# A change to a kernel

A Trainium2 kernel in Tile. Each change is traced through the code before it is run; then its result is given, and at the end why.

## The inputs

From the reference program:

~~~python
D_MODEL = 1024
BATCH = 1
SEQ = 2048
DEPTH = 1
GRID_W = 64
CTX_LEN = 256
N_HEADS_A = 8
HEAD_DIM_A = 128
WIDTH_A = N_HEADS_A * HEAD_DIM_A
QKV_CONV = 3
CHUNK = 64
WIDTH_B = 1024
N_GROUPS_B = 8
CONV_B = 3
N_DIR = 2
SPLIT_SIZES = (3 * WIDTH_A, WIDTH_A, 2 * N_DIR * N_HEADS_A, WIDTH_B, WIDTH_B, WIDTH_B, WIDTH_B, D_MODEL, D_MODEL)
IN_COLS = sum(SPLIT_SIZES)
DN_ALPHA = (2.0 * DEPTH) ** 0.25
DN_BETA = (8.0 * DEPTH) ** -0.25
LN_EPS = 1e-5
RMS_EPS = 1e-6
L2_EPS = 1e-6
kernel_name = "hybrid_gdn_shortconv_dit_block"
_first_inputs = setup_inputs
_drawn_inputs = setup_inputs
def setup_inputs(seed: int = 0) -> dict:
    key = jax.random.key(seed)
    ks = jax.random.split(key, 20)
    f32 = jnp.float32
    nrm = lambda k, shape, s: jax.random.normal(k, shape, f32) * s
    dt = jnp.exp(jax.random.uniform(ks[9], (DEPTH, N_DIR, N_HEADS_A), f32, np.log(1e-3), np.log(1e-1)))
    return {
        "x": nrm(ks[0], (BATCH, SEQ, D_MODEL), 1.0),
        "c": nrm(ks[1], (BATCH, D_MODEL), 1.0),
        "ctx": nrm(ks[2], (BATCH, CTX_LEN, D_MODEL), 1.0),
        "c_ctx": nrm(ks[3], (D_MODEL,), 1.0),
        "w_mod": nrm(ks[4], (DEPTH, D_MODEL, 3 * D_MODEL), 0.5 * D_MODEL ** -0.5),
        "b_mod": nrm(ks[5], (DEPTH, 3 * D_MODEL), 0.01),
        "w_in": nrm(ks[6], (DEPTH, D_MODEL, IN_COLS), D_MODEL ** -0.5),
        "b_in": nrm(ks[7], (DEPTH, IN_COLS), 0.01),
        "conv_qkv_w": nrm(ks[8], (DEPTH, QKV_CONV, 3 * WIDTH_A), QKV_CONV ** -0.5),
        "a_log": jnp.log(jax.random.uniform(ks[10], (DEPTH, N_DIR, N_HEADS_A), f32, 1.0, 16.0)),
        "dt_bias": dt + jnp.log(-jnp.expm1(-dt)),
        "o_norm_w": 1.0 + nrm(ks[11], (DEPTH, HEAD_DIM_A), 0.01),
        "conv_b_w": nrm(ks[12], (DEPTH, CONV_B, WIDTH_B), CONV_B ** -0.5),
        "conv_b_b": nrm(ks[13], (DEPTH, WIDTH_B), 0.01),
        "w_a": nrm(ks[14], (DEPTH, WIDTH_A, D_MODEL), DN_BETA * WIDTH_A ** -0.5),
        "w_b": nrm(ks[15], (DEPTH, WIDTH_B, D_MODEL), DN_BETA * WIDTH_B ** -0.5),
        "w_out": nrm(ks[16], (DEPTH, D_MODEL, D_MODEL), DN_BETA * D_MODEL ** -0.5),
        "ln_g": 1.0 + nrm(ks[17], (DEPTH, D_MODEL), 0.01),
        "ln_b": nrm(ks[18], (DEPTH, D_MODEL), 0.01),
    }
def setup_inputs(seed=0):
    import zlib
    import numpy as np
    out = dict(_first_inputs(seed))
    spreads = {}
    factors = {'ctx': 8.0,
     'c_ctx': 8.0,
     'b_mod': 8.0,
     'b_in': 8.0,
     'a_log': 8.0,
     'dt_bias': 5.424,
     'o_norm_w': 8.0,
     'conv_b_b': 8.0,
     'ln_g': 5.75,
     'ln_b': 5.802}
    for name, (base, spread) in spreads.items():
        noise = np.random.default_rng([zlib.crc32(name.encode()), seed]).standard_normal(out[name].shape)
        drawn = base * np.exp(spread * noise) if base else spread * noise
        out[name] = __import__('jax').numpy.asarray(drawn.astype(out[name].dtype))
    for name, factor in factors.items():
        out[name] = (out[name] * factor).astype(out[name].dtype)
    return out
def setup_inputs(seed=0):
    import zlib
    import numpy as np
    out = dict(_drawn_inputs(seed))
    spreads = {}
    factors = {'o_norm_w': 200.0,
     'conv_b_b': 200.0,
     'ln_g': 170.495,
     'ln_b': 180.538,
     'conv_b_w': 14.899,
     'w_b': 3.656}
    for name, (base, spread) in spreads.items():
        noise = np.random.default_rng([zlib.crc32(name.encode()), seed]).standard_normal(out[name].shape)
        drawn = base * np.exp(spread * noise) if base else spread * noise
        out[name] = __import__('jax').numpy.asarray(drawn.astype(out[name].dtype))
    for name, factor in factors.items():
        out[name] = (out[name] * factor).astype(out[name].dtype)
    return out
~~~

## The kernel

This version passes the check below. Parts that the changes do not touch are left out, as marked.

~~~python
from contextlib import ExitStack, contextmanager
import concourse.bass as bass
import concourse.tile as tile
from concourse import mybir
from concourse.masks import make_identity
F32 = mybir.dt.float32
FR = mybir.dt.float32r
AF = mybir.ActivationFunctionType
ALU = mybir.AluOpType
PSUM = bass.MemoryType.PSUM
DRAM = bass.MemoryType.DRAM
AXX = mybir.AxisListType.X
P = 128
D = 1024
KT = 8
H = 8
NX = 16
NCH = 18
L2_EPS = 1e-6
RMS_EPS = 1e-6
LN_EPS = 1e-5
DN_ALPHA = 2.0 ** 0.25
NEG = -1.0e30
FILL = lambda i: {-3: 24, -2: 84, -1: 56}[i] if i < 0 else 24 if i < 16 else 24 if i < 25 else 27
JOBS = [("b", t) for t in (1, 2, 0, 3)] + [("a", g) for g in range(4)]
ORDER, LATE = "1675243", "43"
GROUPS = [[6, 7, 8, 9], [4, 5, 10, 11], [2, 3, 12, 13], [0, 1, 14, 15]]
def bc(ap, n):
    return ap.to_broadcast([ap.shape[0], ap.shape[1], n])
class Kern:
    def __init__(self, tc):
        self.tc = tc
# ... lines 33 to 38 stand in the diff
        make_identity(nc, ident)
        self.ident = ident
        def blk(name, pat, sl, n, scale=None, **kw):
            t = pool.tile([P, n], F32, name=name)
            nc.vector.reduce_sum(t, sl(ident.rearrange(pat, **kw)), axis=mybir.AxisListType.XY if n == 1 else AXX)
            return t
        one = lambda name, b, lo, hi: blk(name, "p (a b) -> p a b", lambda v: v[:, :, lo:hi], 1, b=b)
        self.m16 = [one("m16l", 32, 0, 16), one("m16h", 32, 16, 32)]
        self.m32 = [one("m32l", 64, 0, 32), one("m32h", 64, 32, 64)]
        self.m64 = [one("m64l", 128, 0, 64), one("m64h", 128, 64, 128)]
        i16 = pool.tile([P, 16], F32, name="i16")
        nc.vector.reduce_sum(i16, ident.rearrange("p (a b) -> p b a", b=16), axis=AXX)
        self.i16 = i16
        io = tmp.tile([P, 16], F32, name="io16")
        nc.gpsimd.iota(io, pattern=[[1, 16]], base=0, channel_multiplier=0, allow_small_or_imprecise_dtypes=True)
        idx = tmp.tile([P, 1], F32, name="idx16")
        pr = tmp.tile([P, 16], F32, name="pr16")
        nc.vector.tensor_tensor(out=pr, in0=i16, in1=io, op=ALU.mult)
        nc.vector.reduce_sum(idx, pr, axis=AXX)
        self.tri16 = []
        for d, op in ((0, ALU.is_gt), (1, ALU.is_lt)):
            t = pool.tile([P, 16], F32, name=f"tri{d}")
            nc.vector.tensor_scalar(out=t, in0=io, scalar1=idx, scalar2=None, op0=op)
            self.tri16.append(t)
        self.mask = []
        for d in range(2):
            cm, st = (-1, 1) if d == 0 else (1, -1)
            mk = pool.tile([P, P], F32, name=f"mask{d}")
            nc.gpsimd.memset(mk, 0.0)
            nc.gpsimd.affine_select(out=mk, in_=mk, compare_op=ALU.is_ge, fill=NEG, base=0,
                                    pattern=[[st, P]], channel_multiplier=cm)
            self.mask.append(mk)
    def gdn_pools(self, es):
        tc = self.tc
        self.gb = self.pool(es, "gb", 2)
        self.g2 = es.enter_context(tc.tile_pool(name="g2", bufs=2, reuse_waits="tile"))
        self.g1 = es.enter_context(tc.tile_pool(name="g1", bufs=1, reuse_waits="tile"))
        self.pg = es.enter_context(tc.tile_pool(name="pg", bufs=2, space=PSUM, reuse_waits="tile"))
        self.pi = es.enter_context(tc.tile_pool(name="pi", bufs=2, space=PSUM, reuse_waits="tile"))
        self.pst = es.enter_context(tc.tile_pool(name="pst", bufs=2, space=PSUM, reuse_waits="tile"))
        self.S = [self.g1.tile([P, H, P], F32, name=f"S{d}") for d in range(2)]
# ... lines 80 to 86 stand in the diff
    def visit_load_q(self, v):
        if v["latent"]:
            v["qT"] = self.g1.tile([P, H, P], F32, name="qT")
            self.nc.sync.dma_start(v["qT"], v["src"]["qT"])
    def visit_load2(self, v):
        nc, g2, d, ci = self.nc, self.g2, v["d"], v["n"]
        src = v["src"]
        v["kt"] = kt = g2.tile([P, H, P], F32, name="kt")
        nc.sync.dma_start(kt, src["k"])
        v["vh"] = g2.tile([P, H, P], F32, name="vh")
        nc.sync.dma_start(v["vh"], src["v"])
        nc.gpsimd.tensor_tensor(out=kt, in0=kt, in1=bc(v["kd8"].unsqueeze(2), P), op=ALU.mult)
    def visit_decay(self, v):
        nc, g2, d, ci = self.nc, self.g2, v["d"], v["n"]
        gcT = self.gc[:, ci, d * 8:d * 8 + 8]
        cj = self.cc[:, ci, d * 8:d * 8 + 8]
        gcb = v["gcb"]
        gl = gcb[:, :, 127 if d == 0 else 0]
        t8 = g2.tile([P, 8], F32, name="t8", bufs=4)
        nc.vector.scalar_tensor_tensor(out=t8, in0=gcT, scalar=-1.0, in1=gl, op0=ALU.mult, op1=ALU.add)
        nc.vector.tensor_scalar(out=t8, in0=t8, scalar1=0.0, scalar2=None, op0=ALU.min)
        yield
        v["kd8"] = kd8 = g2.tile([P, 8], F32, name="kd8", bufs=4)
        nc.scalar.activation(out=kd8, in_=t8, func=AF.Exp)
        v["d8"] = d8 = g2.tile([P, 8], F32, name="d8", bufs=4)
        nc.scalar.activation(out=d8, in_=gl, func=AF.Exp)
        if v["latent"]:
            v["qd"] = qd = g2.tile([P, H, P], F32, name="qd", bufs=3)
            nc.scalar.activation(out=qd, in_=gcb, func=AF.Exp)
        yield
        nc.vector.tensor_tensor(out=kd8, in0=kd8, in1=cj, op=ALU.mult)
# ... lines 118 to 123 stand in the diff
        yield
        nc.vector.tensor_tensor(out=gcb, in0=gcb, in1=bc(cj.unsqueeze(2), P), op=ALU.mult)
    def gram_load(self, v, name):
        v[name] = self.g2.tile([P, H, P], F32, name=name, bufs=3)
        if v["again"]:
            self.nc.sync.dma_start(v[name], v["keep"][name])
    def gram(self, v, name, rhs):
        nc = self.nc
        N, kT, keep = v[name], v["kT"], v["keep"][name]
        if v["again"]:
            nc.vector.tensor_tensor(out=N, in0=N, in1=v["gcb"], op=ALU.mult)
            return
        for g in range(2):
            hs = slice(4 * g, 4 * g + 4)
            kk = self.pg.tile([P, 4, P], F32, name="gram")
            for h in range(4 * g, 4 * g + 4):
                nc.tensor.matmul(kk[:, h - 4 * g, :], kT[:, h, :], rhs[:, h, :], start=True, stop=True)
            if v["latent"]:
                kc = self.g1.tile([P, 4, P], F32, name="zat", bufs=2)
                nc.scalar.copy(out=kc, in_=kk)
                nc.scalar.dma_start(keep[:, hs], kc)
            nc.vector.tensor_tensor(out=N[:, hs], in0=kk, in1=v["gcb"][:, hs], op=ALU.mult)
    def inv_base(self, v):
        nc, g2, d, N = self.nc, self.g2, v["d"], v["N"]
        v["n32"] = n32 = g2.tile([P, H, 32], F32, name="n32")
        for g in range(4):
            s = slice(32 * g, 32 * g + 32)
            nc.scalar.mul(out=n32[s], in_=N[s, :, s], mul=-1.0)
        yield
        n16 = g2.tile([P, H, 16], F32, name="n16")
        rows = lambda t: t.unsqueeze(1).to_broadcast([P, H, 16])
        nc.scalar.mul(out=n16, in_=n32[:, :, 0:16], mul=self.m16[0])
        yield
        nc.vector.scalar_tensor_tensor(out=n16, in0=n32[:, :, 16:32], scalar=self.m16[1], in1=n16, op0=ALU.mult, op1=ALU.add)
        nc.vector.tensor_tensor(out=n16, in0=n16, in1=rows(self.tri16[d]), op=ALU.mult)
        R = g2.tile([P, H, 16], F32, name="R16")
        nc.gpsimd.tensor_copy(out=R, in_=rows(self.i16))
        order = list(range(0, 15) if d == 0 else range(15, 0, -1))
        left = lambda j: slice(j + 1, 16) if d == 0 else slice(0, j)
        def row(j):
            c = left(j)
            w = c.stop - c.start
            t = g2.tile([P, H * 15], F32, name="rb", bufs=3)[:, 0:H * w].rearrange("p (h c) -> p h c", c=w)
            nc.vector.stream_shuffle(t, n16[:, :, c], [j] * 16 + [16 + j] * 16)
            return t
        yield
        nxt = row(order[0])
        for i, j in enumerate(order):
            t, c = nxt, left(j)
            nc.vector.tensor_tensor(out=t, in0=t, in1=bc(R[:, :, j:j + 1], c.stop - c.start), op=ALU.mult)
            if i < 14:
                nxt = row(order[i + 1])
            nc.vector.tensor_tensor(out=R[:, :, c], in0=R[:, :, c], in1=t, op=ALU.add)
            yield
        v["r32"] = r32 = g2.tile([P, H, 32], F32, name="r32")
        for hf in range(2):
            nc.scalar.mul(out=r32[:, :, 16 * hf:16 * hf + 16], in_=R, mul=self.m16[hf])
        yield
        v["r32t"] = r32t = g2.tile([P, H, 32], F32, name="r32t")
        nc.vector.transpose(self.fl(r32t), self.fl(r32))
    @staticmethod
    def fl(t):
        return t.rearrange("p h c -> p (h c)")
    def inv_w16(self, v):
        nc = self.nc
        wp = self.pi.tile([P, H, 32], F32, name="pinv")
        for h in range(H):
            for g in range(4):
                s = slice(32 * g, 32 * g + 32)
                nc.tensor.matmul(wp[s, h, :], v["n32"][s, h, :], v["r32t"][s, h, :], start=True, stop=True)
        v["w16"] = self.g2.tile([P, H, 32], F32, name="w16", bufs=1)
        with self.tc.high_priority(100):
            nc.scalar.copy(out=v["w16"], in_=wp)
    def inv_d16(self, v):
        nc, g2 = self.nc, self.g2
# ... lines 199 to 209 left out
        nc, g2, r32, r32t = self.nc, self.g2, v["r32"], v["r32t"]
# ... lines 211 to 220 left out
    def inv_w32(self, v):
# ... lines 222 to 227 left out
        for _, p2 in self.blocks(v["d"], 32):
            with self.tc.high_priority(100):
                nc.scalar.copy(out=w32[p2], in_=wp[p2])
    def inv_d32(self, v):
# ... lines 232 to 242 left out
        for p1, _ in blks:
# ... lines 244 to 266 left out
    def st_ks(self, v):
# ... lines 268 to 271 left out
        for g in range(2):
            ps = self.pst.tile([P, 4, P], F32, name="pst")
            for h in range(4 * g, 4 * g + 4):
                nc.tensor.matmul(ps[:, h - 4 * g, :], v["kT"][:, h, :], S[:, h, :], start=True, stop=True)
# ... lines 276 to 278 left out
    def st_v(self, v, g):
        nc = self.nc
        ps = self.pst.tile([P, 4, P], F32, name="pst")
        for h in range(4 * g, 4 * g + 4):
            nc.tensor.matmul(ps[:, h - 4 * g, :], v["R"][:, h, :], v["vh"][:, h, :], start=True, stop=True)
        v["v2", g] = v2 = self.g2.tile([P, 4, P], F32, name="v2")
        with self.tc.high_priority(100):
            nc.scalar.copy(out=v2, in_=ps)
    def st_o(self, v, g):
        nc, S, v2 = self.nc, self.S[v["d"]], v["v2", g]
        if v["latent"]:
            po = self.pst.tile([P, 4, P], F32, name="pst")
            for h in range(4 * g, 4 * g + 4):
                j = h - 4 * g
                nc.tensor.matmul(po[:, j, :], v["qd"][:, h, :], S[:, h, :], start=True, stop=False)
                nc.tensor.matmul(po[:, j, :], v["QK"][:, h, :], v2[:, j, :], start=False, stop=True)
            v["o_cb"][0](g, po)
    def st_u(self, v, g):
        nc, S, v2 = self.nc, self.S[v["d"]], v["v2", g]
        pu = self.pst.tile([P, 4, P], F32, name="pst")
        for h in range(4 * g, 4 * g + 4):
            nc.tensor.matmul(pu[:, h - 4 * g, :], v["kt"][:, h, :], v2[:, h - 4 * g, :], start=True, stop=True)
# ... lines 301 to 306 left out
    def load_w(self, w, m):
        parts = [self.wp.tile([P, KT, P], FR, name=n) for n in ("wh", "wl")]
        for t, src in zip(parts, self.w_d[w][m]):
            self.nc.sync.dma_start(t.bitcast(F32), src)
        return parts
# ... lines 312 to 321 left out
    def build(self, I, out):
        tc, nc, es = self.tc, self.nc, self.es
        self.I = I
        x2 = I["x"][0]
        self.w_in = I["w_in"][0]
        es.enter_context(tc.tile_pool(name="edge", bufs=1, side="right")).tile([P, 24], F32, name="edge")
# ... lines 328 to 338 left out
        self.w_d = {w: [[dt(f"{w}{p}d{m}", [P, KT, P]) for p in "hl"] for m in range(8)] for w in ("w_b", "w_a")}
        self.za_d = [dt(f"zad{i}", [4, P, H, P]) for i in range(4)]
        self.ga_d = [dt(f"gad{i}", [H, P, 512]) for i in range(4)]
        self.gb_d = [dt(f"gbd{i}", [H, P, 512]) for i in range(4)]
        self.mb_d = [dt(f"mbd{i}", [H, P, 512]) for i in range(4)]
        self.mg_d = [dt(f"mgd{i}", [H, P, 512]) for i in range(4)]
        self.ya_d = [dt(f"yad{i}", [H, P, 512]) for i in range(4)]
# ... lines 346 to 361 left out
        e1, eb, ef, e2, ew = (ExitStack() for _ in range(5))
# ... lines 363 to 377 left out
    def pool(self, es, name, bufs=1, **kw):
        return es.enter_context(self.tc.tile_pool(name=name, bufs=bufs, reuse_waits="tile", **kw))
    def projections(self, es, eb, cp):
        nc, I = self.nc, self.I
# ... lines 382 to 432 left out
        with self.tc.manual_schedule(engines={mybir.EngineType.PE}):
            for _ in steps:
# ... lines 435 to 438 left out
        at = None if t else [self.hb[1][2 * b:2 * b + 2] for b in range(4)]
        return [y for b in (0, 2) for y in self.tokens(self.st, [x[b], x[b + 1]], not t, at and at[b:b + 2])]
    def units(self, pair):
# ... lines 442 to 448 left out
        def phase(name, opening):
            def go():
                if "es" in ph:
                    ph["es"].close()
                ph["es"] = ExitStack()
                opening(ph["es"])
            return go
        def add(c0, evac, bias=None):
            out.append(dict(c0=c0, evac=evac, bias=bias))
# ... lines 458 to 473 left out
        def branch(m):
# ... lines 475 to 498 left out
            def evac_z(i, j, src):
# ... lines 500 to 504 left out
                for dst, part in zip(self.yb_d[tts(j)], (yh.bitcast(F32), zs)):
# ... lines 506 to 518 left out
        def open_g(e):
            ph["ev"] = self.pool(e, "eg", 2)
            if pair == 1:
                for i, part in enumerate(self.decays(self.pool(e, "gt"))):
                    part() if i == 0 else self.later(7 * i, part)
        first = len(out)
        for seg, dst in ((5, self.gb_d), (4, self.ga_d), (None, self.za_d)):
            for m in range(0, 8, 2):
                def evac(i, j, src, seg=seg, dst=dst, m=m):
                    b = (24 + m if seg is None else bcol(seg, m)) + i
                    zs = ph["ev"].tile([P, 512], F32, name="c11") if (i, j) == (0, 0) else src
                    if seg is None:
# ... lines 531 to 537 left out
                add(3072 + m * P if seg is None else cols(seg, m), evac)
# ... lines 539 to 557 left out
    def prep_b(self, k):
# ... lines 559 to 561 left out
        put = lambda c, src, eng=None: self.split(*self.B[c, k], src, eng)
        put("1", b11)
        put("3", b22, nc.vector)
        sub(b11, b12, b11)
        put("2", b21)
        sub(b12, b22, b12)
        put("5", b11, nc.vector)
        put("7", b12)
        sub(b12, b22, b11)
        put("6", b12, nc.vector)
        sub(b12, b12, b21)
        put("4", b12)
# ... lines 574 to 584 left out
    def renew(self):
        nc = self.nc
        tiles = {}
# ... lines 588 to 593 left out
        for i, c in enumerate(ORDER):
# ... lines 595 to 598 left out
            yield
    def parts_of_w(self):
# ... lines 601 to 603 left out
        def part(w, m):
# ... lines 605 to 608 left out
            for dst, src in zip(self.w_d[w][m], (hi, lo)):
                nc.sync.dma_start(dst, src.bitcast(F32))
        for i in range(16):
            self.later(4 + 14 * i, lambda i=i: part(("w_b", "w_a")[i // 8], i % 8))
    def gate_rows(self, pool):
# ... lines 614 to 616 left out
        for i in range(17):
# ... lines 618 to 634 left out
            yield
    def strassen(self, units):
# ... lines 637 to 639 left out
        def load(u):
            u["raw"] = []
            for kh in range(2):
                raw = ap.tile([P, 4, 256], F32, name=f"raw{kh}", bufs=2)
                nc.sync.dma_start(raw, self.w_in[512 * kh:512 * kh + 512, u["c0"]:u["c0"] + 256].rearrange("(k p) n -> p k n", p=P))
                u["raw"].append(raw)
# ... lines 646 to 666 left out
        def unit(u, nxt):
# ... lines 668 to 677 left out
            def combine(c, ps):
# ... lines 679 to 681 left out
                elif c == "6":
                    nc.vector.tensor_tensor(out=t["u2"], in0=ps, in1=t["u2"], op=ALU.add)
                elif c == "7":
                    t["u3"] = tile("u3")
                    nc.vector.tensor_tensor(out=t["u3"], in0=ps, in1=t["u2"], op=ALU.add)
                elif c == "5":
# ... lines 688 to 690 left out
                elif c == "2":
                    evac(0, 0, ps)
                elif c == "4":
# ... lines 694 to 698 left out
            for j, c in enumerate(ORDER):
# ... lines 700 to 711 left out
                if nxt or c not in "243":
                    post()
                else:
                    self.pending.append(post)
                if "renew" in u:
                    next(u["renew"])
                if nxt:
                    if j == 0:
                        sums(nxt)
                    split(nxt, c)
# ... lines 722 to 726 left out
        yield
        for n, cur in enumerate(units):
            nxt = units[n + 1] if n + 1 < len(units) else None
            if nxt:
                load(nxt)
            unit(cur, nxt)
# ... lines 733 to 736 left out
        self.pending.append(units[-1]["close"])
    def later(self, n, fn):
        self.due.append((self.tick + n, fn))
    def run_due(self):
# ... lines 741 to 743 left out
        for _, fn in now:
            fn()
    def modulation(self, cp, wmp):
        nc, I = self.nc, self.I
# ... lines 748 to 776 left out
        parts = (1, 3, 5)
# ... lines 778 to 784 left out
        pr = [pd.tile([4, 512], F32, name="pd") for _ in range(4)]
        mm = nc.tensor.matmul
        sl = [slice(m * 512, (m + 1) * 512) for m in range(4)]
        for k in range(KT):
            if k in parts:
                wh, wl = (wmp.tile([P, 2048], FR, name=n, bufs=2) for n in ("wmh", "wml"))
                for m in range(4):
                    self.split(wh[:, sl[m]], wl[:, sl[m]], wm[k][:, sl[m]], nc.vector if m % 2 else None)
            for m in range(4):
                if k in parts:
                    mm(pr[m], cr4[:, k, :], wh[:, sl[m]], start=False, stop=False)
                    mm(pr[m][0:2], cr4[:, k, 0:2], wl[:, sl[m]], start=False, stop=False)
                else:
                    mm(pr[m], cs4[:, k, :], wm[k][:, sl[m]], start=(k == 0), stop=(k == KT - 1))
# ... lines 799 to 809 left out
        for m in range(4):
            if m % 2:
                nc.vector.tensor_copy(out=mrow[:, sl[m]], in_=pr[m])
            else:
                nc.scalar.copy(out=mrow[:, sl[m]], in_=pr[m])
# ... lines 815 to 836 left out
    def tokens(self, pool, srcs, act=False, xs=None):
        nc, n = self.nc, len(srcs)
        xs = xs or [[pool.tile([P, D], F32, name="xt", bufs=None if pool is self.st else 2)] for _ in srcs]
# ... lines 840 to 949 left out
    def logits(self, pair):
# ... lines 951 to 956 left out
        for j, parts in enumerate(((("1", 0), ("2", 4)), (("1", 0), ("5", 0), ("3", 4)))):
            ps = self.pd.tile([P, 512], F32, name="pd")
            seq = [(a, b) for c, k0 in parts for k in range(4)
# ... lines 960 to 964 left out
    def decays(self, g1):
        abT = self.abT
        nc, I = self.nc, self.I
        tl = lambda n: g1.tile([P, NCH, 16], F32, name=n)
        tt = nc.vector.tensor_tensor
        ts = lambda o, i, a, op, b=None, op1=None: (nc.vector.tensor_scalar(out=o, in0=i, scalar1=a, scalar2=b, op0=op, op1=op1)
                                                    if op1 is not None else
                                                    nc.vector.tensor_scalar(out=o, in0=i, scalar1=a, scalar2=None, op0=op))
        stt = nc.vector.scalar_tensor_tensor
        rate = g1.tile([P, 16], F32, name="rate")
        dtb = g1.tile([P, 16], F32, name="dtb")
        rows = lambda t: t.unsqueeze(1).to_broadcast([P, NCH, 16])
        xg, y, z, p = tl("xg"), tl("gy"), tl("gz"), tl("gp")
        def logs():
# ... lines 979 to 981 left out
            tt(out=xg, in0=abT[:, :, 0:16], in1=rows(dtb), op=ALU.add)
            stt(out=y, in0=xg, scalar=-1.0, in1=xg, op0=ALU.mult, op1=ALU.max)
            nc.scalar.activation(out=y, in_=y, func=AF.Exp, scale=-1.0)
            ts(z, y, 2.0, ALU.add)
            nc.vector.reciprocal(z, z)
            tt(out=z, in0=z, in1=y, op=ALU.mult)
            tt(out=y, in0=z, in1=z, op=ALU.mult)
            ts(p, y, 1.0 / 17.0, ALU.mult)
            for k in (15, 13, 11, 9, 7, 5, 3):
                stt(out=p, in0=p, scalar=1.0 / k, in1=y, op0=ALU.add, op1=ALU.mult)
            stt(out=p, in0=p, scalar=1.0, in1=z, op0=ALU.add, op1=ALU.mult)
            ts(xg, xg, 0.0, ALU.max)
            stt(out=p, in0=p, scalar=2.0, in1=xg, op0=ALU.mult, op1=ALU.add)
            stt(out=p, in0=p, scalar=-1.0, in1=rows(rate), op0=ALU.mult, op1=ALU.mult)
            nc.scalar.activation(out=y, in_=abT[:, :, 16:32], func=AF.Exp, scale=-1.0)
            ts(y, y, 1.0, ALU.add)
            nc.vector.reciprocal(y, y)
            rk = g1.tile([P, NCH, 8], F32, name="rk")
            ts(rk, self.ssk, L2_EPS, ALU.add)
            nc.vector.reciprocal(rk, rk)
            for d in range(2):
                tt(out=self.cc[:, :, 8 * d:8 * d + 8], in0=y[:, :, 8 * d:8 * d + 8], in1=rk, op=ALU.mult)
        def sums():
            gv = p.rearrange("p c (d h) -> p d c h", d=2)
            cs = self.pt.tile([P, 2, NCH, 8], F32, name="pt")
            for d in range(2):
                tr = g1.tile([P, P], F32, name=f"tri{d}")
                nc.gpsimd.memset(tr, 1.0)
                nc.gpsimd.affine_select(out=tr, in_=tr, compare_op=ALU.is_ge, fill=0.0, base=0,
                                        pattern=[[1 - 2 * d, P]], channel_multiplier=2 * d - 1)
                nc.tensor.matmul(cs[:, d], tr, gv[:, d], start=True, stop=True)
            nc.vector.tensor_copy(out=self.gc.rearrange("p c (d h) -> p d c h", d=2), in_=cs)
            nc.scalar.activation(out=self.ngam, in_=self.gc, func=AF.Exp)
            ts(self.ngam, self.ngam, -1.0, ALU.mult)
        def turn():
            flat = self.gc.rearrange("p c h -> p (c h)")
            for i in range(3):
                tp = self.pt.tile([96, P], F32, name="pt")
                nc.tensor.transpose(tp, flat[:, 96 * i:96 * i + 96], self.ident)
                row = g1.tile([96, P], F32, name="gcrow", bufs=2)
                nc.vector.tensor_copy(out=row, in_=tp)
                nc.sync.dma_start(self.gc_d[6 * i:6 * i + 6, :].rearrange("c (h t) -> (c h) t", t=P), row)
        return [logs, sums, turn]
    def window(self, es, settle):
        tc, nc, I = self.tc, self.nc, self.I
        fa = es.enter_context(tc.tile_pool(name="fa", bufs=1, side="right", reuse_waits="tile"))
        fe = es.enter_context(tc.tile_pool(name="fe", bufs=2, side="right", reuse_waits="tile"))
        self.gk = self.pool(self.ek, "gk", side="right")
        cur = {k: (fa.tile([P, 512], FR, name=f"ah{k}"), fa.tile([P, 512], FR, name=f"al{k}")) for k in range(KT)}
        got = {}
        def fetch(job, k):
            if job[0] == "b":
                for t, src in zip(cur[k], self.yb_d[job[1]]):
                    nc.sync.dma_start(t.bitcast(F32), src[k])
            else:
                got[k] = fe.tile([P, 512], F32, name="yr", bufs=8)
                nc.sync.dma_start(got[k], self.ya_d[job[1]][k])
        def feed(job, k, eng=None):
            if job[0] == "b":
                fetch(job, k)
            else:
                self.split(*cur[k], got.pop(k), eng)
        def ahead(job, m):
            gt = fe.tile([P, 512], F32, name="gt")
            if job[0] == "b":
                nc.sync.dma_start(gt, self.gb_d[job[1]][m])
                return gt, None
            mt = fe.tile([P, 512], F32, name="mt")
            for i, c in enumerate(GROUPS[job[1]][::2]):
                sl = slice((c % 4) * P, (c % 4) * P + 256)
                nc.sync.dma_start(gt[:, 256 * i:256 * i + 256], self.ga_d[c // 4][m][:, sl])
                nc.sync.dma_start(mt[:, 256 * i:256 * i + 256], self.mb_d[c // 4][m][:, sl])
            return gt, mt
        def evac(job, m, ps, gt, mt):
# ... lines 1056 to 1062 stand in the diff
        self.job_at, self.tail = 0, False
        for k in range(KT):
            fetch(jobs[0], k)
        w0 = self.load_w("w_b", 0)
        while self.pending:
            self.pending.pop(0)()
        settle()
        pd = self.pf
        def fillers():
            mm = nc.tensor.matmul
            fed, w = True, [w0]
            for jn, job in enumerate(jobs):
                nxt = jobs[jn + 1] if jn + 1 < len(jobs) else None
                self.job_at = jn
                if self.tail:
                    yield
                while not ready(job):
                    yield True
                W = "w_b" if job[0] == "b" else "w_a"
                if not fed:
                    w = [self.load_w(W, 0)]
                    for k in range(KT):
                        fetch(job, k)
                    if not self.tail:
                        yield True
                    if job[0] == "a":
                        for k in range(KT):
                            feed(job, k, nc.vector if self.tail and k % 2 else None)
                fed = False
                for m in range(8):
                    ps = pd.tile([P, 512], F32, name="pf")
                    wh, wl = w.pop(0)
# ... lines 1095 to 1103 stand in the diff
                    for k in range(KT):
                        ah, al = cur[k]
                        mm(ps, wh[:, k, :], ah, start=(k == 0), stop=False)
                        yield
                        mm(ps, wh[:, k, :], al, start=False, stop=False)
                        yield
                        mm(ps, wl[:, k, :], ah, start=False, stop=(k == KT - 1))
                        if m == 7 and fed:
                            feed(nxt, k, nc.vector if self.tail and k % 2 else None)
                        if k < KT - 1:
                            yield
                    evac(job, m, ps, *end)
                    yield
        def src(d, n):
            tt, b = n // 4, n % 4
            s = dict(kT=self.kT_d[tt][b], k=self.k_d[tt][b], v=self.v_d[tt][b],
                     gc=self.gc_d[n, d * 1024:(d + 1) * 1024].partition_broadcast(P))
            if tt < 4:
                s["qT"] = self.qT_d[tt][b]
            return s
        order = [[16, 17] + list(range(16)), [17, 16] + list(range(15, -1, -1))]
        late = []
        def o_cb(n, again):
            op = {}
            def ahead():
                for g in range(2 if again else 0):
                    op[g] = self.g1.tile([P, 4, P], F32, name="op", bufs=2)
                    nc.sync.dma_start(op[g], self.o_d[n][:, 4 * g:4 * g + 4])
            def cb(g, po):
                hs = slice(4 * g, 4 * g + 4)
                ot = self.g1.tile([P, 4, P], F32, name="ot", bufs=4)
                if not again:
                    nc.scalar.copy(out=ot, in_=po)
                    nc.scalar.dma_start(self.o_d[n][:, hs], ot)
                else:
                    nc.vector.tensor_tensor(out=ot, in0=po, in1=op[g], op=ALU.add)
                    late.append((n, hs, ot))
            return cb, ahead
        vs, seen = [], set()
        for s in range(18):
            for d in range(2):
                n = order[d][s]
                vs.append(dict(d=d, n=n, latent=n < 16, first=s == 0, src=src(d, n), o_cb=o_cb(n, n < 16 and n in seen),
                               again=n < 16 and n in seen,
                               keep=dict(N=self.kk_d[n], QK=self.kq_d[n]) if n < 16 else dict(N=None, QK=None)))
                seen.add(n)
        nv = len(vs)
        fil = fillers()
        def dense(n):
            for _ in range(n):
                if next(fil, None):
                    return
        ET = mybir.EngineType
        with tc.manual_schedule(engines={ET.PE, ET.DVE, ET.Activation, ET.Pool, ET.SP}):
            norms, sol, turned = iter(()), iter(()), []
            def go(it, n=1):
                for _ in range(n):
                    next(it, None)
# ... lines 1162 to 1183 stand in the diff
                    self.visit_load2(v1)
                    self.inv_w16(v1)
                if v2 and v2["latent"]:
# ... lines 1187 to 1197 stand in the diff
                    self.st_v(v0, 1)
                go(sol)
                if v1:
                    self.inv_x16(v1)
                go(dec)
# ... lines 1203 to 1208 stand in the diff
                go(sol, 2)
                if v0:
                    self.st_u(v0, 0)
                if v1:
                    self.inv_w32(v1)
                go(dec)
# ... lines 1215 to 1220 stand in the diff
                    turned.append((n, parts))
                go(norms)
                go(sol, 2)
                if i >= -1:
# ... lines 1225 to 1235 stand in the diff
                    self.inv_w64(v1)
                go(norms)
                go(sol, 9)
                go(dec)
                if i < -1:
                    dense(FILL(i) - FILL(i) // 2)
                if v3:
                    self.gram(v3, "N", v3["kT"])
# ... lines 1244 to 1258 stand in the diff
        shp = list(x.shape)
        y = pool.tile(shp, F32, name="nry", bufs=2)
        t = pool.tile(shp, F32, name="nrt", bufs=1)
        I32 = mybir.dt.int32
        nc.vector.tensor_scalar(out=y.bitcast(I32), in0=x.bitcast(I32), scalar1=-0.5, scalar2=float(0x5F3759DF), op0=ALU.mult, op1=ALU.add)
        for _ in range(3):
            nc.vector.scalar_tensor_tensor(out=t, in0=y, scalar=-0.5, in1=y, op0=ALU.mult, op1=ALU.mult)
            nc.vector.tensor_tensor(out=t, in0=t, in1=x, op=ALU.mult)
            nc.vector.scalar_tensor_tensor(out=y, in0=t, scalar=1.5, in1=y, op0=ALU.add, op1=ALU.mult)
        return y
    def norm(self, n, parts):
# ... lines 1270 to 1275 stand in the diff
                nc.scalar.activation(out=jk, in_=o[:, j, :], func=AF.Square, accum_out=ms[:, hs.start + j:hs.start + j + 1])
            yield
        e8 = g2.tile([P, H], F32, name="e8")
        nc.vector.tensor_scalar(out=e8, in0=self.ssq[:, n, :], scalar1=L2_EPS, scalar2=RMS_EPS * P, op0=ALU.add, op1=ALU.mult)
        nc.vector.scalar_tensor_tensor(out=ms, in0=ms, scalar=1.0 / P, in1=e8, op0=ALU.mult, op1=ALU.add)
        ms = self.rsqrt(g2, ms)
        yield
        for hs, o in parts:
            for j in range(4):
                nc.scalar.mul(out=o[:, j, :], in_=o[:, j, :], mul=ms[:, hs.start + j:hs.start + j + 1])
            yield
    def norm_out(self, n, parts):
# ... lines 1288 to 1301 stand in the diff
        wo = I["w_out"][0]
        vec, gp, mm = nc.vector, nc.gpsimd, nc.tensor.matmul
        po = self.pool(es, "po", 6, space=PSUM)
        bo = self.pool(es, "bo")
        self.B = B = {}
        for c in ORDER:
            for k in range(4):
                B[c, k] = bo.tile([P, 512], FR, name=f"oh{c}{k}"), bo.tile([P, 512], FR, name=f"ol{c}{k}")
        bank = lambda: po.tile([P, 512], F32, name="po")
        def go(n):
            for _ in range(n):
                next(fil, None)
        eo = ExitStack()
        gate = self.pool(eo, "og").tile([P, D], F32, name="gate")
        st = self.pool(eo, "ow", 5)
        er = ExitStack()
        rp = self.pool(er, "or")
        rows = rp.tile([3, D], F32, name="rows")
        ones = rp.tile([3, P], F32, name="ones")
        nc.vector.memset(ones, 1.0)
        nc.sync.dma_start(rows[0:2], self.gate_d)
        nc.sync.dma_start(rows[2:3], I["b_mod"][:, 2048:3072])
        go(24)
        for hf in range(2):
            cs = slice(512 * hf, 512 * hf + 512)
            pg = bank()
            mm(pg, ones, rows[:, cs], start=True, stop=True)
            nc.scalar.mul(out=gate[:, cs], in_=pg, mul=0.5)
        er.close()
        def operands():
            b = {}
            def load(k, i):
                j, kk = ((0, k), (1, k), (1, k + 4), (0, k + 4))[i]
                b[k, i] = st.tile([P, 512], F32, name="ow")
                nc.scalar.dma_start(b[k, i], wo[kk * P:kk * P + P, 512 * j:512 * j + 512])
            sub = lambda o, x, y: vec.tensor_tensor(out=o, in0=x, in1=y, op=ALU.subtract)
            for i in range(4):
                load(0, i)
            yield
            for k in range(4):
                b11, b12, b22, b21 = b4 = [b.pop((k, i)) for i in range(4)]
                put = lambda c, src, eng=None: self.split(*B[c, k], src, eng)
                for i, t in enumerate(b4):
                    cs = slice(512, D) if i in (1, 2) else slice(0, 512)
                    (gp if i % 2 else vec).tensor_tensor(out=t, in0=t, in1=gate[:, cs], op=ALU.mult)
                    yield
                if k < 3:
                    for i in range(5 - 4):
                        load(k + 1, i)
                put("1", b11)
                yield
                put("3", b22, vec)
                yield
                sub(b11, b12, b11)
                put("2", b21)
                yield
                sub(b12, b22, b12)
                put("5", b11, vec)
                yield
                put("7", b12)
                yield
                sub(b12, b22, b11)
                put("6", b12, vec)
                yield
                sub(b12, b12, b21)
                put("4", b12)
                yield
                if k < 3:
                    for i in range(5 - 4, 4):
                        load(k + 1, i)
        for _ in operands():
            go(9)
        eo.close()
        units = [(gi, p) for gi in range(4) for p in range(2)]
        pools = [self.pool(es, "o0")]
        A, raw, src = {}, {}, {}
        def load(u):
            gi, p = units[u]
            raw[u] = [pools[u % 2].tile([P, 4, 256], F32, name=f"raw{kh}") for kh in range(2)]
            for kh in range(2):
                nc.sync.dma_start(raw[u][kh], self.mg_d[gi][4 * kh:4 * kh + 4, :, 256 * p:256 * p + 256].rearrange("k p n -> p k n"))
# ... lines 1383 to 1387 left out
        def sums(u, eng):
# ... lines 1389 to 1392 left out
            for e, o, a, b, op in ((eng, s1, a21, a22, ALU.add), (vec, s2, s1, a11, ALU.subtract),
                                   (eng, s3, a11, a21, ALU.subtract), (vec, s4, a12, s2, ALU.subtract)):
                if u or o is not s2:
# ... lines 1396 to 1403 left out
        for _ in fil:
            pass
        ew.close()
        pools.append(self.pool(es, "o1"))
# ... lines 1408 to 1416 left out
        for u, (gi, p) in enumerate(units):
            more = u + 1 < len(units)
            n = GROUPS[gi][2 * p] * P
# ... lines 1420 to 1430 left out
            def put(i, j):
                o = part(t, i, j)
                vec.bn_stats(ls[:, i, j], o)
                left[i] -= 1
                if left[i]:
                    return
                mv = op.tile([P, 2], F32, name="lnmv")
                vec.bn_aggr(mv, ls[:, i].rearrange("p a b -> p (a b)"))
                nc.scalar.activation(out=mv[:, 1:2], in_=mv[:, 1:2], func=AF.Sqrt, bias=self.eps_ln)
                vec.reciprocal(mv[:, 1:2], mv[:, 1:2])
                for j in range(2):
                    cs = slice(512 * j, 512 * j + 512)
                    o = part(t, i, j)
                    stt(out=o, in0=o, scalar=mv[:, 0:1], in1=lng[:, cs], op0=ALU.subtract, op1=ALU.mult)
                    stt(out=o, in0=o, scalar=mv[:, 1:2], in1=lnb[:, cs], op0=ALU.mult, op1=ALU.add)
                    nc.sync.dma_start(out2[n + i * P:n + i * P + P, cs], o)
            kept = {}
            for j, c in enumerate(ORDER):
# ... lines 1449 to 1459 left out
                elif c == "6":
                    tt(out=u2, in0=ps, in1=u2, op=ALU.add)
                elif c == "7":
                    tt(out=u3, in0=ps, in1=u2, op=ALU.add)
                elif c == "5":
                    tt(out=z, in0=ps, in1=u3, op=ALU.add)
                    add_x(1, 1, z)
                    put(1, 1)
                    add_x(0, 1, u2)
                    add_x(1, 0, u3)
                elif c == "2":
                    add_x(0, 0, ps)
                    put(0, 0)
                elif c == "4":
                    tt(out=u3, in0=u3, in1=ps, op=ALU.subtract)
                    put(1, 0)
                else:
                    tt(out=u2, in0=ps, in1=u2, op=ALU.add)
                    put(0, 1)
# ... lines 1479 to 1482 left out
_INS = ["x", "c", "ctx", "c_ctx", "w_mod", "b_mod", "w_in", "b_in", "conv_qkv_w", "a_log", "dt_bias", "o_norm_w",
        "conv_b_w", "conv_b_b", "w_a", "w_b", "w_out", "ln_g", "ln_b"]
# ... lines 1485 to 1500 left out
~~~

## The check

Each version is built for the chip and then run in the instruction-level simulator with its race detector on. The run must end, and the outputs must be finite and agree with the reference within bounds. A version can fail by a data race, a semaphore race, a deadlock, NaN or inf, wrong values, a read of memory that it has not written, or a refusal by the build. The simulator fills memory that was never written with NaN and refuses most reads of bytes that still belong to an earlier tile. Tile gives a tile its slot at its first write; tiles of one tag take their slots in the order in which the code first writes them, while other ready work may be reordered; a deadlock over slots is found when the kernel is built.

## Change 1, to the kernel above

~~~diff
--- before.py
+++ after.py
@@ -33,6 +33,7 @@
         self.nc = tc.nc
         self.es = ExitStack()
         self.due, self.tick, self.phase_of, self.pending, self.tail = [], 0, {}, [], False
+        self.hold, self.early = [], True
     def consts(self, pool, tmp):
         nc = self.nc
         ident = pool.tile([P, P], F32, name="ident")
@@ -80,7 +81,7 @@
     def visit_load(self, v):
         nc, g2 = self.nc, self.g2
         src = v["src"]
-        v["kT"] = self.gk.tile([P, H, P], F32, name="kT", bufs=3)
+        v["kT"] = self.gk.tile([P, H, P], F32, name="kT", bufs=4)
         nc.sync.dma_start(v["kT"], src["kT"])
         v["gcb"] = self.gb.tile([P, H, P], F32, name="gcb")
         nc.sync.dma_start(v["gcb"].rearrange("p h t -> p (h t)"), src["gc"])
@@ -118,6 +119,7 @@
         for h in range(H):
             nc.vector.scalar_tensor_tensor(out=gcb[:, h, :], in0=gcb[:, h, :], scalar=gcT[:, h:h + 1], in1=self.mask[d],
                                            op0=ALU.subtract, op1=ALU.min)
+        yield
         nc.scalar.activation(out=gcb, in_=gcb, func=AF.Exp)
         if v["latent"]:
             nc.gpsimd.tensor_tensor(out=qd, in0=qd, in1=v["qT"], op=ALU.mult)
@@ -1056,7 +1058,8 @@
             nc.vector.scalar_tensor_tensor(out=gt, in0=gt, scalar=1.0, in1=ps, op0=ALU.add, op1=ALU.mult)
             if job[0] == "a":
                 (nc.vector if self.tail else nc.gpsimd).tensor_tensor(out=gt, in0=gt, in1=mt, op=ALU.add)
-            nc.sync.dma_start((self.mb_d if job[0] == "b" else self.mg_d)[job[1]][m], gt)
+            put = lambda: nc.sync.dma_start((self.mb_d if job[0] == "b" else self.mg_d)[job[1]][m], gt)
+            put() if self.tail or self.early else self.hold.append(put)
         jobs = JOBS
         done = set()
         ready = lambda j: j[0] == "b" or done.issuperset(GROUPS[j[1]])
@@ -1095,9 +1098,10 @@
                     end = ahead(job, m)
                     if m < 7:
                         w.append(self.load_w(W, m + 1))
-                    elif nxt is not None and ready(nxt):
+                    elif fed:
+                        w.append(self.load_w("w_b" if nxt[0] == "b" else "w_a", 0))
+                    if m == 6 and nxt is not None and ready(nxt):
                         fed = True
-                        w.append(self.load_w("w_b" if nxt[0] == "b" else "w_a", 0))
                         if nxt[0] == "a":
                             for k in range(KT):
                                 fetch(nxt, k)
@@ -1162,22 +1166,27 @@
             def turn():
                 for n, parts in turned:
                     self.norm_out(n, parts)
-                    done.add(n)
+                    self.hold.append(lambda n=n: done.add(n))
                 turned.clear()
+            shelf = []
+            def ship(all=False):
+                for fn in shelf + (self.hold if all else []):
+                    fn()
+                shelf[:] = [] if all else self.hold
+                self.hold.clear()
+            self.visit_load(vs[0])
             for i in range(-3, nv):
                 get = lambda k: vs[i + k] if 0 <= i + k < nv else None
-                v0, v1, v2, v3 = get(0), get(1), get(2), get(3)
+                v0, v1, v2, v3, v4 = (get(k) for k in range(5))
                 dec = self.visit_decay(v3) if v3 else iter(())
+                self.early = i < -1
                 if i < -1:
                     dense(FILL(i) // 2)
                 if v0:
                     self.st_ks(v0)
                     v0["o_cb"][1]()
                 if v3:
-                    self.visit_load(v3)
                     self.gram_load(v3, "N")
-                if v2 and v2["latent"]:
-                    self.gram_load(v2, "QK")
                 go(sol, 2)
                 go(norms)
                 if v1:
@@ -1187,11 +1196,14 @@
                     self.gram(v2, "QK", v2["qT"])
                 if i == -1 or v2 and v2["again"] or not v2:
                     dense(8)
-                if v3:
-                    self.visit_load_q(v3)
+                ship()
                 go(sol, 2)
                 if v1:
                     self.inv_d16(v1)
+                if v3:
+                    self.visit_load_q(v3)
+                if v4:
+                    self.visit_load(v4)
                 go(sol)
                 if v0:
                     self.st_v(v0, 0)
@@ -1203,6 +1215,7 @@
                 turn()
                 if i >= -1:
                     dense(4)
+                ship()
                 go(sol, 2)
                 if v0:
                     self.st_o(v0, 0)
@@ -1215,6 +1228,8 @@
                 go(sol, 2)
                 if v0:
                     self.st_o(v0, 1)
+                if v3 and v3["latent"]:
+                    self.gram_load(v3, "QK")
                 if late:
                     n, parts = late[0][0], [late.pop(0)[1:], late.pop(0)[1:]]
                     norms = self.norm(n, parts)
@@ -1225,11 +1240,13 @@
                     dense(4)
                 if v0:
                     self.st_u(v0, 1)
+                go(dec)
                 if v1:
                     self.inv_d32(v1)
+                ship()
+                go(norms)
+                go(sol, 2)
                 go(dec)
-                go(norms)
-                go(sol, 9)
                 if i >= -1:
                     dense(8)
                 if v1:
@@ -1244,15 +1261,18 @@
                     sol = self.inv_base(v3)
                 if i == -1 or v3 and v3["again"] or not v3:
                     dense(8)
+                ship()
                 if v1:
                     self.inv_d64(v1)
                 go(sol, 2)
                 go(norms)
                 if i == -1 or not v3 or not v3["again"]:
                     dense(8)
-                go(sol)
+            ship()
+            ship(True)
             go(norms, 9)
             turn()
+            ship(True)
             return fil
     def rsqrt(self, pool, x):
         nc = self.nc
@@ -1270,6 +1290,9 @@
         nc = self.nc
         g1, g2 = self.g1, self.g2
         ms = g2.tile([P, H], F32, name="ms")
+        self.za = [g1.tile([P, 4, P], F32, name="zat", bufs=2) for _ in parts]
+        for (hs, _), za in zip(parts, self.za):
+            nc.sync.dma_start(za, self.za_d[n // 4][n % 4][:, hs, :])
         for hs, o in parts:
             for j in range(4):
                 jk = g1.tile([P, P], mybir.dt.bfloat16, name="jk")
@@ -1288,14 +1311,12 @@
         nc, g1 = self.nc, self.g1
         gi, = [g for g in range(4) if n in GROUPS[g]]
         sl = slice(GROUPS[gi].index(n) * P, GROUPS[gi].index(n) * P + P)
-        for hs, o in parts:
-            za = g1.tile([P, 4, P], F32, name="zat", bufs=2)
-            nc.sync.dma_start(za, self.za_d[n // 4][n % 4][:, hs, :])
+        for (hs, o), za in zip(parts, self.za):
             tp = self.pg.tile([P, 4, P], F32, name="gram")
             for j in range(4):
                 nc.tensor.transpose(tp[:, j, :], o[:, j, :], self.ident)
             nc.vector.scalar_tensor_tensor(out=za, in0=tp, scalar=self.cvT[:, 104:105], in1=za, op0=ALU.mult, op1=ALU.mult)
-            nc.sync.dma_start(self.ya_d[gi][hs, :, sl].rearrange("h p t -> p h t"), za)
+            self.hold.append(lambda hs=hs, za=za: nc.sync.dma_start(self.ya_d[gi][hs, :, sl].rearrange("h p t -> p h t"), za))
     def final(self, es, ew, x2, out2, fil):
         nc, I = self.nc, self.I
         self.tail = True
~~~

### Trace

1. The diff in order.
   - `__init__`: adds `self.hold`, `self.early`.
   - `visit_load`: `kT` goes from 3 to 4 slots (+4096 B per partition in `gk`).
   - `visit_decay`: one more `yield`.
   - `evac`: its store of `gt` is put in `hold` unless tail or early.
   - `fillers`: `fed` and the fetches move to m == 6; the weight load stays at m == 7.
   - `turn`, `ship`: `done.add` is held, and a two-stage queue `hold` -> `shelf` is added.
   - Loop: `visit_load` for v4, `gram_load` "QK" for v3, moved `go(...)` calls, four `ship()` calls, and three flushing ones after the loop.
   - `norm` / `norm_out`: the two `zat` tiles (tag `zat`, pool `g1`, `bufs=2`) are now allocated and loaded in `norm`, and their stores to `ya_d` go into `hold`.

2. Is every visit loaded once? `self.visit_load(vs[0])` runs before the loop. At i = -3 v4 is vs[1]; at i = 31 it is vs[35]; after that `get(4)` is None. Every visit has `kT` and `gcb` before use. For `kT`, the v4 load follows `st_ks(v0)`, the last reader of v0's tile, so v1, v2, v3, v4 fill four slots. For `gcb` (2 slots), v4 takes v2's slot, last read by `self.gram(v2, "QK", v2["qT"])`, which precedes the load. Both close.

3. Does `visit_decay` still finish before `gram(v3, "N", ...)`? It has four yields now, so five advances are needed. The `go(dec)` calls come after `inv_x16`, after `inv_w32`, before `inv_d32`, after `inv_d32`, and after `go(sol, 9)`. That is five, so the final multiply by `cj` runs.

4. Does `inv_base` finish? It has 3 + 15 + 1 = 19 yields, hence 20 advances. From its creation: 2 at the end, then 2, 2, 1, 1, 2, 2, 2, 2 give 16; the new `go(sol, 2)` gives 18, and `go(sol, 9)` reaches 27. It ends before `sol` is replaced, and `r32t` is ready for `inv_w16` in the following iteration.

5. Is the earlier QK load sound? At i = 17, v3 is vs[20] (s = 10, d = 0, n = 8), the first `again` visit. Its QK was stored for vs[19] (n = 8) by `gram(v2, "QK", ...)` in the same i = 17, above `gram_load(v3, "QK")`. The DRAM write comes earlier in the program. QK has 3 slots: v0's is read by `st_o(v0, 1)` just above, leaving v1, v2, v3. This closes.

6. Can `gram`'s `kc`, also tag `zat`, fall between the new load and `norm_out`? The norms start at i = 20, where v3 is vs[23]. All visits from index 20 on are `again`, and `gram` returns before `kc` for them. Closed by `if v["again"]: ... return`.

7. Does `norm` finish before `norm_out`? It needs five working advances. `go(norms)` runs after `turned.append`, after `inv_d32`, after `inv_w64`, after `inv_d64`, and at the top of the next iteration. That is five before `turn()`. `self.za` is replaced only at the first advance of the next norm, which comes after that `turn()`. The Python names are right.

8. When is a `zat` slot free for the next norm? At i = 20, `late` gets two entries and `go(norms)` allocates za0, za1 and issues `nc.sync.dma_start(za, self.za_d...)`. Both slots of `bufs=2` are taken.
   At i = 21:
   - `turn()` runs `norm_out`: transposes, the Vector multiply into za0 and za1, then `self.hold.append(lambda ...: nc.sync.dma_start(self.ya_d..., za))` twice. No store is emitted yet.
   - `dense(4)`, then `ship()`: `for fn in shelf + ([])` runs only what was shelved before; `shelf[:] = ... self.hold` moves the two stores to the shelf. They are still not emitted.
   - `st_o(v0, 0)`, `st_u(v0, 0)`, `inv_w32`, `st_o(v0, 1)`, with no `ship()` among them.
   - `norms = self.norm(n, parts)`, then `go(norms)`: za2 and za3 are allocated and their loads are emitted on SP.
   - `dense(4)`, `st_u(v0, 1)`, `go(dec)`, `inv_d32`, and then `ship()`: only here are the stores of za0 and za1 emitted, on SP.

9. Could the new loads wait harmlessly? za2's first write needs za0's slot. A tile is released only after all its accessors, and the store of za0 is one of them. That store stands after za2's load in the SP stream, and the block is opened with `tc.manual_schedule(engines={ET.PE, ET.DVE, ET.Activation, ET.Pool, ET.SP})`, so SP keeps the written order. SP therefore waits at the load of za2 for a release that needs an SP instruction behind it. This is a cycle. Visits 20 to 35 are consecutive `again` visits, so `late` is certain to be filled at i = 21, and the case does not hang on timing. In the old code load, multiply and immediate store were together in `norm_out`, so each tile's store stood before the next load.

10. Does the held `gt` store meet the same trouble? A block of m takes 24 filler steps, and `ahead` for m + 2 comes 24 steps after `ahead` for m + 1. In an `again` iteration the span from the ship after `inv_d32` through the next two ships is 16 + 8 = 24 steps. An evacuation on the first of these is stored before step 25, so it just fits. In the last iterations, where v3 is None, both conditional `dense(8)` calls run and the span can be 32, a possible second cycle that depends on the phase. It comes after i = 21 in any case.

11. The held `done.add(n)` is queued behind that visit's `ya_d` stores in the same list, so `ready` cannot turn true before the stores are emitted. The moved `fetch(nxt, k)` at m == 6 takes 8 `yr` slots, and for a "b" job it would overwrite nothing, since it only fires when `nxt[0] == "a"`. The weight load at m == 7 now uses `elif fed`. The space growth from `kT` cannot be totalled here, since other pool lines are left out.

12. Ranking: the `zat` cycle at i = 21 is certain, because it comes from written SP order and two slots. The `gt` cycle is only possible and comes later. No uninitialised read or ordering gap was found before these. A slot deadlock is reported while the kernel is built, so the forecast is a deadlock over `zat`.

Verdict before the run: it deadlocks (chance of passing: 5 in 100).

### Result

The version deadlocked.

~~~text
DeadlockException: Deadlock detected!
Tile zat_24990 (needed by I-24992, InstDMACopy from kernel.py::1295) is waiting for a slot of tag 'zat' (without tag= or offset=, a tile's tag is its name) of pool 'g1' (bufs=2); all of that tag's slots are held by zat_24554, zat_24555.
Tile pst_25415 (needed by I-25416, InstMatmult from kernel.py::295) is waiting for a slot of tag 'pst' (without tag= or offset=, a tile's tag is its name) of pool 'pst' (bufs=2); all of that tag's slots are held by pst_25353, pst_25372.
Tile qd_25405 (needed by I-25406, InstActivation from kernel.py::116) is waiting for a slot of tag 'qd' (without tag= or offset=, a tile's tag is its name) of pool 'g2' (bufs=3); all of that tag's slots are held by qd_24141, qd_24530, qd_24966.
If the tiles on a line above must be live at the same time, raise bufs= for their tag or give some of them another tag.
  line 1518, in kernel: with _tile.TileContext(nc) as tc:
~~~

## Trying a fix

Steps 8 and 9 found it: zat_24990 is the first new `za` of `norm`, while zat_24554 and zat_24555 hold both slots because their `ya_d` stores still sit on `shelf`. The pst and qd lines likely follow. A `ship()` ahead of the next norm's loads is needed.

~~~diff
--- before.py
+++ after.py
@@ -1231,4 +1231,5 @@
                 if v3 and v3["latent"]:
                     self.gram_load(v3, "QK")
+                ship()
                 if late:
                     n, parts = late[0][0], [late.pop(0)[1:], late.pop(0)[1:]]
~~~

`turn()` holds the stores, the ship after `dense(4)` shelves them, and the new one emits them before `norm` writes new `zat` tiles; no space is added. `done` now also turns true one ship earlier, so the first "a" job likely starts in the `dense(8)` of i = 24. From there the tightest held `gt` store, evacuated at step 336, goes out after step 360, just before step 361 needs its slot. The unknown space total for `kT` remains. Chance of passing: 79 in 100.

The patched version passed the check.

The run confirms that emitting the shelved `ya_d` stores before the next norm's loads closes the fault; the patched version was not run on a chip. It cures the fault. It gives up one ship of delay: whatever is shelved there reaches SP sooner, `gt` stores included. The step arithmetic and the phase at i = 24 were not shown by the run. The held `gt` stores still depend on that phase where v3 is None.

## Why change 1 failed

The deciding rule is that a slot frees only after all of a tile's accessors, while SP under `manual_schedule` keeps the written order. It comes from Tile's release rule, and the message bears it out by naming the holders of the slots. With the two-stage queue, the call that counts is the second `ship()`, which emits the store.

In the kernel before the change, load, multiply and store stood together in `norm_out`, so each store preceded the next load.

On a chip. The build stops while the instructions are being ordered, so no program exists and nothing reaches a chip.

The trace in hindsight. The forecast of the trace was right, and steps 8 and 9 decided it.

Recounted: 19 yields in `inv_base` against 27 advances, 4 yields in `visit_decay` against 5, 5 advances for `norm`, and 24 and 32 filler steps in step 10.

Step 10's second cycle over `gt` depended on the phase. The patched version keeps the same 32-step span and builds, so that cycle is not met there. Its pass also settles the space doubt of step 11, which rested on left-out pool lines.

To carry over. When a store is put in a deferred queue, its tile's load is moved earlier, and both are issued on one engine that keeps the written order, walk one full iteration and check that the call which really emits the store comes before the write that needs the slot again. With a two-stage queue, count the second call, not the first.
